# A change to a kernel

A Trainium2 kernel in raw Bass. Each change is traced through the code before it is run; then its result is given, and at the end why.

## The inputs

From the reference program:

~~~python
D_MODEL = 1024
BATCH = 1
SEQ = 512
DEPTH = 1
CHUNK = 64
Q_BLOCK = 128
CONV_DIM = D_MODEL // 2
CONV_WIDTH = 3
N_HEADS = 8
NOPE_DIM = 64
ROPE_DIM = 32
V_DIM = 64
Q_LORA = 384
KV_LORA = 256
ROPE_THETA = 10000.0
D_FF = 2816
PLE_DIM = 256
EPS = 1e-6
QK_DIM = NOPE_DIM + ROPE_DIM
SPLIT_SIZES = (CONV_DIM, CONV_DIM, CONV_DIM, Q_LORA, KV_LORA, ROPE_DIM, D_MODEL, D_MODEL)
N_IN = CONV_DIM * 3 + Q_LORA + KV_LORA + ROPE_DIM + 2 * D_MODEL
DEPTH_2 = 2
N_MIXERS = 3
EXPAND = 2
D_INNER = EXPAND * D_MODEL
GLA_HEADS = 4
GLA_DK = D_MODEL // GLA_HEADS
GLA_DV = D_INNER // GLA_HEADS
GLA_RANK = 16
GLA_GATE_NORM = 16.0
GLA_CHUNK = 64
DSA_HEADS = 16
DSA_HEAD_DIM = D_INNER // DSA_HEADS
IDX_HEADS = 8
IDX_DIM = 64
TOPK_MAX = 256
ATTN_SCALE = DSA_HEAD_DIM ** -0.5
INDEX_SCALE = (IDX_HEADS ** -0.5) * (IDX_DIM ** -0.5)
CONV_WIDTH_2 = 31
ROPE_THETA_2 = 500000.0
DSA_ROT_DIM = DSA_HEAD_DIM // 4
IDX_ROT_DIM = IDX_DIM // 4
ALPHA = (2 * DEPTH_2) ** 0.25
NORM_EPS = 1e-5
def setup_inputs(seed=0):
    out = dict(first_inputs(seed))
    for name, value in second_inputs(seed + 1).items():
        if name != "x":
            out[name + "_2"] = value
    return out
def setup_inputs(seed=0):
    import zlib
    import numpy as np
    out = dict(_drawn_inputs(seed))
    spreads = {}
    factors = {'g_q_lat': 8.0,
     'g_kv_lat': 7.359,
     'b_ffn_conv': 7.149,
     'gla_b_a_2': 7.194,
     'gla_gn_g_2': 8.0}
    for name, (base, spread) in spreads.items():
        noise = np.random.default_rng([zlib.crc32(name.encode()), seed]).standard_normal(out[name].shape)
        drawn = base * np.exp(spread * noise) if base else spread * noise
        out[name] = __import__('jax').numpy.asarray(drawn.astype(out[name].dtype))
    for name, factor in factors.items():
        out[name] = (out[name] * factor).astype(out[name].dtype)
    return out
~~~

## The kernel

This version passes the check below. Parts that the changes do not touch are left out, as marked.

~~~python
import numpy as np
from contextlib import ExitStack
import concourse.bass as bass
from concourse import mybir
F32 = mybir.dt.float32
F32R = mybir.dt.float32r
I32 = mybir.dt.int32
U32 = mybir.dt.uint32
ACT = mybir.ActivationFunctionType
ALU = mybir.AluOpType
P = 128
T = 512
# ... lines 13 to 20 left out
JF = DFF // P
HJ = JF // 2
# ... lines 23 to 39 left out
EARLY_HALF, LATE_HALF = slice(0, T // 2), slice(T // 2, T)
SEVEN = 7
STAGES = [("lat", 6), ("attn", NH - 2 + 3 * JC + 2), ("mix", 3 * KD), ("wo", KD), ("res1", 1),
          ("up0", 2 * HJ), ("down0", 12), ("up1", 2 * HJ), ("down1", 12),
# ... lines 44 to 158 left out
def build(nc, ins, out):
    ctx = ExitStack()
    with ctx:
# ... lines 162 to 214 left out
        f_hi, f_lo = pair(0, HJ)
# ... lines 216 to 238 left out
        def seven_tokens(t, k):
            x = ((op_hi[:, k], op_lo[:, k]) if t == 0 else (op_hi[:, 4 + k], op_lo[:, 4 + k]) if t in (3, 5) else
                 (apart_hi[:, k], apart_lo[:, k]) if t in (1, 4) else (mixed_hi[:, k], mixed_lo[:, k]))
            some = LATE_HALF if t in (4, 5, 6) else EARLY_HALF
# ... lines 243 to 249 left out
        def kept_late(m):
            return fx[:, 8, LATE_HALF if m % 2 else EARLY_HALF]
# ... lines 252 to 261 left out
        down_third_hi = half_tiles(r2, 22, 2)
        down_mixed_hi, down_mixed_lo = whole_tiles(r2, 28, 4), whole_tiles(area, 4, 4)
        def down_third_lo(k):
            return (spare_mask, spare_reset)[k // 2][:, LATE_HALF if k % 2 else EARLY_HALF]
# ... lines 266 to 281 left out
        def down_tokens(t, k):
            if t == 4:
                return down_third_hi[:, k], down_third_lo(k)
            x = (f_hi[:, k], f_lo[:, k]) if t in (0, 1) else (f_hi[:, 4 + k], f_lo[:, 4 + k]) if t in (3, 5) else (down_mixed_hi[:, k], down_mixed_lo[:, k])
            some = LATE_HALF if t in (1, 5, 6) else EARLY_HALF
# ... lines 287 to 289 left out
        def down_kept_late(g):
            return fx[:, 4, LATE_HALF if g % 2 else EARLY_HALF]
# ... lines 292 to 295 left out
        def down_apart_tokens(k):
            return ps[2 * (k % 2)]
        def down_mixed_tokens(k):
            return ps[2 * (k % 2) + 1]
        PAIRS = KD // 2
# ... lines 301 to 404 left out
        S = {}
# ... lines 406 to 428 left out
        stage("tmix", 1,
              ["e0", "l0", "y0", "e1", "l1", "y1", "apart0", "mixed0", "e2", "y2", "l2", "apart1", "mixed1", "e3", "y3", "l3", "apart2", "mixed2", "apart3", "mixed3"],
              sum([[f"t{n}{x[1]}" for n in (3, 1, 2, 4)] if x[0] == "t" else [f"lapart{x[1]}", f"lmixed{x[1]}"] for x in TOKEN_ORDER], []),
# ... lines 432 to 450 left out
        for half in (0, 1):
            stage(f"up{half}", HJ, ["g0", "ge", "v0", "hi"],
# ... lines 453 to 457 left out
            late = 5 - half
            stage(f"tdown{half}", 1, [x for i in range(HJ) for x in (
                      ([f"{n}{i - late - 1}" for n in ("first", "third", "mixed")] if 0 <= i - late - 1 < 4 else [])
                      + ([f"x{i}"] if i < 4 else [f"y{i - 4}"] if i < 8 else []) + ([f"l{i - late}"] if 0 <= i - late < 4 else []))],
                  [x for i in range(HJ) for x in (
                      ([f"l{n}{i - late - 1}" for n in ("first", "third", "mixed")] if 0 <= i - late - 1 < 4 else [])
                      + ([f"t{n}{i - late}" for n in (3, 1, 2, 4)] if 0 <= i - late < 4 else []))], [])
# ... lines 465 to 549 left out
        def ple_stage(name, t):
            first = ["g0", "g1", "hi0", "g2", "hi1", "t0", "g3", "hi2", "t1", "hi3", "t2", "t3"]
            late = [x for m in range(4, KD) for x in (f"g{m}", f"hi{m}", f"t{m}")]
            if t:
                stage(name, 1, first + late,
# ... lines 555 to 628 left out
        def _(sp):
# ... lines 630 to 696 left out
            early, late = C0["mla_bias"], C0["inv_freq"]
            sp.dma_start(cst[:, 0:early], ins["consts"][:, 0:early]).then_inc(cst_in, 16)
            sp.dma_start(cst[:, late:], ins["consts"][:, late:]).then_inc(cst_in, 16)
# ... lines 700 to 703 left out
            sp.dma_start(cst[:, early:late], ins["consts"][:, early:late]).then_inc(cst_rest, 16)
# ... lines 705 to 967 left out
        def _(pe):
# ... lines 969 to 1232 left out
            def gate_pair(m):
                both, early, late = both_bank[:, EARLY_HALF], apart_bank[:, EARLY_HALF], apart_bank[:, LATE_HALF]
                seven(m, 0, both, start=True)
                seven(m, 1, late, start=True)
# ... lines 1237 to 1242 left out
                seven(m, 5, late, stop=True)
# ... lines 1244 to 1267 left out
            early, late = [(k, k) for k in range(KD - 1)], [(KD - 1, KD - 1)]
# ... lines 1269 to 1274 left out
            blocks(ps[0][:, :], u % 2, late, mix_hi, mix_lo, start=False).then_inc(unit_done, 1)
            blocks(ps[1][:, :], (u + 1) % 2, early[2:] + late, mix_hi, mix_lo, start=False).then_inc(unit_done, 1)
# ... lines 1277 to 1337 left out
            for half in (0, 1):
# ... lines 1339 to 1341 left out
                if half:
# ... lines 1343 to 1348 left out
                    with pe.Fori(0, (HJ - 1) // 2) as i:
# ... lines 1350 to 1354 left out
                else:
# ... lines 1356 to 1360 left out
                    for blk in range(4, HJ):
# ... lines 1362 to 1368 left out
                pe.wait_ge(up_d.sem, up_d.at("lo", HJ - 2))
# ... lines 1370 to 1385 left out
                def down_rest(g, out, first, start):
                    for k in range(3):
                        if g == PAIRS * half and first == 0 and k == 2:
                            pe.wait_ge(up_d.sem, up_d.at("lo", HJ - 1))
# ... lines 1390 to 1395 left out
                for j in DOWN:
                    g = PAIRS * half + j
                    both, early, late = down_both[:, EARLY_HALF], down_apart[:, EARLY_HALF], down_apart[:, LATE_HALF]
# ... lines 1399 to 1403 left out
                    down_seven(g, 1, late, start=True)
# ... lines 1405 to 1410 left out
                    down_seven(g, 5, late)
# ... lines 1412 to 1676 left out
            def ln_blockwise(u0, name):
                a, d = S[name]["act"], S[name]["dve"]
                n = len(ln_tiles(name))
                late = [(n - 2) % 3, (n - 1) % 3]
                columns = [3 - sum(late), 3, *late]
                for c in range(4):
                    s = (u0 + c) % 2
                    pe.wait_ge(split_ready, u0 + c + 1)
                    for kk in range(2):
                        k = 2 * c + kk
                        pe.wait_ge(a.sem, a.at(f"hi{k}"))
                        for m in columns:
                            if k == 0 and m in late:
                                pe.wait_ge(a.sem, a.at(f"e{6 + late.index(m)}"))
# ... lines 1691 to 1928 left out
        def _(act):
# ... lines 1930 to 2110 left out
            ta, td, tz = enter(act, "act", "tmix", (), "attn")
            load_p(ins["p"])
            def tokens_in(j):
                if j >= 2:
                    act.wait_ge(td.sem, td.at(f"t4{j - 2}"))
                ta.done(act.activation(upper_early(j), h[:, j, EARLY_HALF], ACT.Copy, scale=gcol("g_mix_pre", j)), f"e{j}")
            def tokens_late(j):
                if j != 1:
                    act.wait_ge(*((d.sem, d.at("gb0")), None, (td.sem, td.at("lmixed0")), (d.sem, d.at("gb1")))[j])
                ta.done(act.activation(apart_tokens(j)[:, EARLY_HALF], h[:, j, LATE_HALF], ACT.Copy, scale=gcol("g_mix_pre", j)), f"l{j}")
            def tokens_lower(j):
                ta.done(act.activation(lower_tokens(j), h[:, 4 + j], ACT.Copy, scale=gcol("g_mix_pre", 4 + j)), f"y{j}")
            def tokens_high(j):
                for x, ready, o, src in (("apart", "t2", apart_hi[:, j], apart_tokens(j)), ("mixed", "t4", mixed_hi[:, j], mixed_tokens(j))):
                    act.wait_ge(td.sem, td.at(f"{ready}{j}"))
                    hi(ta, f"{x}{j}", o, src[:, :])
# ... lines 2127 to 2133 left out
            def seven_high(m, t):
# ... lines 2135 to 2141 left out
                elif first:
                    act.wait_ge(td.sem, td.total)
# ... lines 2144 to 2170 left out
            for m in GATED:
# ... lines 2172 to 2184 left out
                seven_kept("k2", m, 2, kept_both[:, LATE_HALF], both)
                mixed_high(m - 2)
                seven_kept("k5", m, 3, kept_late(m), apart_bank[:, LATE_HALF])
# ... lines 2188 to 2237 left out
            for half in (0, 1):
                name = f"up{half}"
                a, d, z = enter(act, "act", name, after="down0" if half else "res1")
                ta, td, tz = enter(act, "act", f"tdown{half}", (), "down0" if half else "res1")
                down_a, late, base = S[f"down{half}"]["act"], 5 - half, PAIRS * half
                def down_tokens_high(k):
                    for x, ready, o, src in (("first", "t2", f_hi[:, k, LATE_HALF], down_apart_tokens(k)[:, EARLY_HALF]),
                                             ("third", "t2", down_third_hi[:, k], down_apart_tokens(k)[:, LATE_HALF]),
                                             ("mixed", "t4", down_mixed_hi[:, k], down_mixed_tokens(k)[:, :])):
                        act.wait_ge(td.sem, td.at(f"{ready}{k}"))
                        hi(ta, f"{x}{k}", o, src)
                def down_seven_high(g, t):
                    if t in (0, 1):
                        act.wait_ge(*(down_product(g - 1, 4 + t) if g > base else (unit_done, down_unit(base) - 1)))
# ... lines 2252 to 2255 left out
                    elif g > base:
                        act.wait_ge(*down_product(g - 1, 6 if t == 2 else 3))
                    else:
                        act.wait_ge(td.sem, td.total)
# ... lines 2260 to 2266 left out
                def ffn_conv(i, n, banks):
                    x, blk = "gv"[n], i + (half * HJ + n * JF)
                    act.wait_ge(d.sem, d.at(x, i))
                    if n and i:
                        act.wait_ge(d.sem, d.at("pr", i - 1))
                    a.done(act.activation(fx[:, 5 + n, :], ps[banks + n][:, :], ACT.Identity, bias=gcol("b_ffn_conv", blk),
                                          scale=gcol("conv_ffn_w", blk + 4 * JF)), f"{x}0")
                    if n == 0:
                        act.wait_ge(d.sem, d.at("g2", i))
                        a.done(act.activation(ps[banks][:, :], fx[:, 5, :], ACT.Gelu_apprx_tanh), "ge")
                def down_kept_in(name, g, t, o, x):
                    act.wait_ge(*down_product(g, t))
                    down_a.done(act.activation(o, x, ACT.Copy), f"{name}{g - base}")
                def ffn_high(i, banks):
                    act.wait_ge(d.sem, d.at("pr", i))
                    if i < 8:
                        o, name = (down_upper(i), f"x{i}") if i < 4 else (down_lower(i - 4), f"y{i - 4}")
                        if i >= 6:
                            act.wait_ge(td.sem, td.at(f"t4{i - 6}"))
                        ta.done(act.activation(o, ps[banks + 1][:, :], ACT.Copy), name)
                    hi(a, "hi", f_hi[:, i], ps[banks + 1][:, :])
                for i in range(HJ):
                    banks = up_bank(half, i)
                    if 0 <= i - late - 1 < 4:
                        down_tokens_high(i - late - 1)
                    if i == HJ - 1:
                        for t in range(4):
                            down_seven_high(base, t)
                    ffn_conv(i, 0, banks)
                    if i == HJ - 1:
                        enter(act, "act", f"down{half}", (), f"tdown{half}")
                        down_kept_in("k1", base, 0, down_kept[:, EARLY_HALF], down_both[:, EARLY_HALF])
                    ffn_conv(i, 1, banks)
                    if i < HJ - 1:
                        ffn_high(i, banks)
                    if 0 <= i - late < 4:
                        k = i - late
                        if k >= 2:
                            act.wait_ge(td.sem, td.at(f"lmixed{k - 2}"))
                        ta.done(act.activation(down_apart_tokens(k)[:, EARLY_HALF], down_upper(k)[:, LATE_HALF], ACT.Copy), f"l{k}")
# ... lines 2307 to 2314 left out
                down_seven_high(base, 4)
                for j in DOWN:
                    g = base + j
# ... lines 2318 to 2321 left out
                    down_kept_in("k2", g, 2, down_kept[:, LATE_HALF], down_both[:, EARLY_HALF])
# ... lines 2323 to 2326 left out
                    down_kept_in("k5", g, 3, down_kept_late(g), down_apart[:, LATE_HALF])
                    if j == 0:
                        act.wait_ge(up_d.sem, up_d.at("pr", HJ - 1))
                        hi(up_a, "hi", f_hi[:, HJ - 1], ps[5][:, :])
# ... lines 2331 to 2750 left out
        def _(dve):
            def lo(steps, name, o, src, high):
                steps.done(dve.tensor_tensor(o, src, high.bitcast(F32), ALU.subtract), name)
# ... lines 2754 to 2759 left out
            def sync(steps, name, i=0):
                dve.wait_ge(steps.sem, steps.at(name, i))
# ... lines 2762 to 3076 left out
            ta, td, tz = enter(dve, "dve", "tmix", (), "attn")
            def gate_scaled(m, ready_a, ready_b):
                banks = (apart_bank, both_bank) if m != 1 else (ps[4], ps[5])
                for g, x, bank, ready in zip("ab", gate_tiles(m), banks, (ready_a, ready_b)):
# ... lines 3081 to 3094 left out
            def tokens_mixed(j):
                early, lower, apart, mixed = upper_early(j), lower_tokens(j), apart_tokens(j), mixed_tokens(j)
                sync(ta, f"y{j}")
                sync(ta, f"l{j}")
                td.done(dve.tensor_tensor(apart[:, LATE_HALF], lower[:, LATE_HALF], apart[:, EARLY_HALF], ALU.subtract), f"t3{j}")
                td.done(dve.tensor_tensor(apart[:, EARLY_HALF], apart[:, EARLY_HALF], early, ALU.subtract), f"t1{j}")
                sync(td, f"t1{j}")
                td.done(dve.tensor_tensor(mixed[:, EARLY_HALF], apart[:, LATE_HALF], early, ALU.add), f"t2{j}")
                sync(td, f"t2{j}")
                td.done(dve.tensor_tensor(mixed[:, LATE_HALF], lower[:, EARLY_HALF], mixed[:, EARLY_HALF], ALU.subtract), f"t4{j}")
            def tokens_low(j):
                for x, o_lo, src, o_hi in (("apart", apart_lo[:, j], apart_tokens(j), apart_hi[:, j]), ("mixed", mixed_lo[:, j], mixed_tokens(j), mixed_hi[:, j])):
                    sync(ta, f"{x}{j}")
                    lo(td, f"l{x}{j}", o_lo, src[:, :], o_hi)
            def seven_sum(m, n):
                before = parts_before(m, 4)
                if n == 0 and m == GATED[0]:
                    sync(td, "lmixed3")
# ... lines 3113 to 3134 left out
            for m in GATED:
                seven_sum(m, 0)
                seven_sum(m, 1)
                if m > GATED[0]:
                    gate_scaled(m - 1, (d.sem, d.at(f"g{m - 1}")), product_done(m - 1, 6))
                seven_low(m, 1)
                seven_sum(m, 2)
                seven_low(m, 2)
                seven_sum(m, 3)
                seven_low(m, 4)
                mix_both(m - 2)
                seven_low(m, 5)
                dve.wait_ge(*product_done(m, 4))
                sync(a, f"k5{m}")
                add(d, f"u{m}", both_bank[:, LATE_HALF], both_bank[:, EARLY_HALF], kept_late(m))
                mix_low(m - 2)
                dve.wait_ge(*product_done(m, 5))
                sync(a, f"k2{m}")
                add(d, f"g{m}", apart_bank[:, :], apart_bank[:, :], kept_both)
            mix_both(KD - 2)
            mix_low(KD - 2)
            gate_scaled(KD - 1, (d.sem, d.at(f"g{KD - 1}")), product_done(KD - 1, 6))
            mix_both(KD - 1)
            mix_low(KD - 1)
            def split_p(a, d, o_hi=p_hi, o_lo=p_lo, raws=p_raw):
                for n in range(2):
                    sync(a, f"ph{n}")
                    lo(d, f"pl{n}", o_lo[:, n], raws[n], o_hi[:, n])
            a, d, z = enter(dve, "dve", "wo")
            d.done(dve.tensor_copy(ones_r, ones), "ones")
            split_p(a, d, p_early_hi, p_early_lo)
            for m in range(1, KD):
                sync(a, f"sq{m}")
                if m > 1:
                    sync(d, f"v{m - 1}")
                add(d, f"v{m}", ps[7][:, :] if m < KD - 1 else acc, sqs(m), sqs(0) if m == 1 else ps[7][:, :])
            a, d, z = enter(dve, "dve", "res1", ())
            def res1_sum(m):
                if m >= 2:
                    sync(a, f"sq{m - 2}")
                stt(d, f"sc{m}", res_tile(m), fbuf[:, m], gcol("g_mix_post", m), ps[6][:, :], ALU.mult, ALU.mult)
                sync(d, f"sc{m}")
                add(d, f"h{m}", res_tile(m), res_tile(m), h[:, m])
            def res1_low(m):
                sync(a, f"hi{m}")
                stt(d, f"lo{m}", op_lo[:, m], res_tile(m), gcol("g_ffn_pre", m), op_hi[:, m].bitcast(F32), ALU.mult, ALU.subtract)
            def res1_squares(m):
                sync(a, f"sq{m}")
                if m > 1:
                    sync(d, f"w{m - 1}")
                add(d, f"w{m}", ps[5][:, :] if m < KD - 1 else acc, sqs(m), sqs(0) if m == 1 else ps[5][:, :])
            sync(a, "sqrt")
            d.done(dve.reciprocal(ln_column(4), ln_column(4)), "rs")
            sync(z, "root")
            for m in range(0, KD, 2):
                res1_sum(m)
                res1_sum(m + 1)
                res1_low(m)
                res1_low(m + 1)
                if m > 2:
                    res1_squares(m - 2)
                if m:
                    res1_squares(m - 1)
            res1_squares(KD - 2)
            res1_squares(KD - 1)
            sync(a, "sqrt2")
            d.done(dve.reciprocal(row_column(6), ln_column(3)), "rs2")
            sync(d, "rs2")
            row_high(d, "2", row_column(6))
            row_low(d, "2", row_column(6))
            row_rows(d, z, "2", "res1", 6)
            for half in (0, 1):
                name = f"up{half}"
                a, d, z = enter(dve, "dve", name, after="down0" if half else "res1")
                ta, td, tz = enter(dve, "dve", f"tdown{half}", (), "down0" if half else "res1")
                late, base = 5 - half, PAIRS * half
                def down_tokens_mixed(k):
                    upper, lower, apart, mixed = down_upper(k), down_lower(k), down_apart_tokens(k), down_mixed_tokens(k)
                    sync(ta, f"l{k}")
                    td.done(dve.tensor_tensor(apart[:, LATE_HALF], lower[:, LATE_HALF], apart[:, EARLY_HALF], ALU.subtract), f"t3{k}")
                    td.done(dve.tensor_tensor(apart[:, EARLY_HALF], apart[:, EARLY_HALF], upper[:, EARLY_HALF], ALU.subtract), f"t1{k}")
                    sync(td, f"t1{k}")
# ... lines 3217 to 3228 stand in the diff
                        dve.wait_ge(*gate_landed(down_unit(g) + 1))
                        dve.wait_ge(lower_in, 16 * (g + 1))
                        if g == base:
                            dve.wait_ge(td.sem, td.total)
                    elif n == 1:
                        dve.wait_ge(down_sum, 4 * g + 1)
                    if g or n >= 2:
                        dve.wait_ge(down_low, 4 * g + n - 2 + 1 if n >= 2 else 4 * g)
                    o, x, y = ((ps[2], down_quarter(g, 1, 0), down_quarter(g, 1, 1)), (ps[3], ps[2][:, :], down_quarter(g, 0, 0)),
                               (ps[2], down_quarter(g, 0, 0), down_quarter(g, 1, 0)), (ps[3], down_quarter(g, 0, 1), ps[3][:, :]))[n]
                    dve.tensor_tensor(o[:, :], x, y, ALU.subtract if n else ALU.add).then_inc(down_sum, 1)
                def down_seven_low(g, t):
                    hi, lo = down_flat(g, t)
                    dve.wait_ge(down_hi, SEVEN * g + t + 1)
                    dve.tensor_tensor(lo, down_source(g, t), hi.bitcast(F32), ALU.subtract).then_inc(down_low, 1)
                def ffn_scaled(i, n, banks):
                    dve.wait_ge(unit_done, U0[name] + (4 if half == 0 and i < 2 else 2 * i + n + 1))
                    mul(d, "gv"[n], ps[banks + n][:, :], ps[banks + n][:, :], rs)
                def ffn_conv(i, n, banks):
                    x, c, y = "gv"[n], ps[banks + n], fx[:, 5 + n, :]
                    blk = i + (half * HJ + n * JF)
                    sync(a, f"{x}0", i)
                    stt(d, f"{x}1", y[:, 1:T], c[:, 0:T - 1], gcol("conv_ffn_w", blk + 2 * JF), y[:, 1:T], ALU.mult, ALU.add)
                    sync(d, f"{x}1", i)
                    stt(d, f"{x}2", y[:, 2:T], c[:, 0:T - 2], gcol("conv_ffn_w", blk), y[:, 2:T], ALU.mult, ALU.add)
                def ffn_product(i, banks):
                    sync(d, "v2", i)
                    sync(a, "ge", i)
                    mul(d, "pr", ps[banks + 1][:, :], ps[banks][:, :], fx[:, 6, :])
                def ffn_low(i, banks):
                    sync(a, "hi", i)
                    lo(d, "lo", f_lo[:, i], ps[banks + 1][:, :], f_hi[:, i])
                for i in range(HJ):
                    banks = up_bank(half, i)
                    if i == HJ - 1:
                        down_seven_sum(base, 0)
                        down_seven_sum(base, 1)
# ... lines 3266 to 3284 stand in the diff
                    ra, rd, rz = enter(dve, "dve", "rope", (), "up0")
                    pos, magic = ps[4][:, :], 1.5 * 2 ** 23
                def rope_angles():
                    rd.done(dve.tensor_copy(pos, rope_cos[:, 1].bitcast(I32)), "pos")
                    sync(rd, "pos")
                    for n in range(2):
                        rd.done(dve.tensor_scalar(later_angle(n), pos, const("inv_freq")[:, 1 + n:2 + n], None, ALU.mult), f"ang{n}")
                    for n in range(2):
                        sync(rd, f"ang{n}")
                        rd.done(dve.tensor_scalar(later_turns(n), later_angle(n), 1.0 / (2 * np.pi), magic, ALU.mult, ALU.add), f"turn{n}")
                def rope_reduced(step):
                    for n in range(2):
                        sync(rd, f"red{step}{n}" if step else f"whole{n}")
                        stt(rd, f"red{step + 1}{n}", later_angle(n), later_turns(n), -TURN[step], later_angle(n), ALU.mult, ALU.add)
                def rope_whole():
                    for n in range(2):
                        sync(rd, f"turn{n}")
                        rd.done(dve.tensor_scalar(later_turns(n), later_turns(n), magic, None, ALU.subtract), f"whole{n}")
                    rope_reduced(0)
                def rope_clipped():
                    rope_reduced(2)
                    for n in range(2):
                        sync(rd, f"red3{n}")
                        rd.done(dve.tensor_scalar(later_angle(n), later_angle(n), PI, -PI, ALU.min, ALU.max), f"clip{n}")
                def rope_signed():
                    for n in range(2):
                        sync(ra, f"abs{n}")
                        rd.done(dve.tensor_scalar(later_turns(n), later_turns(n), -1.0, np.pi / 2, ALU.mult, ALU.add), f"quarter{n}")
                    for n in range(2):
                        sync(ra, f"sin{n}")
                        rd.done(dve.tensor_scalar(rope_sin[:, 1 + n, :], rope_sin[:, 1 + n, :], const("sign")[:, 1 + n:2 + n], None, ALU.mult), f"sin{n}")
                    split_p(ra, rd)
                name = f"down{half}"
                a, d, z = enter(dve, "dve", name, after=f"up{half}")
                def down_squares(m):
                    sync(a, f"sq{m}")
                    if m > 1:
                        sync(d, f"v{m - 1}")
                    add(d, f"v{m}", ps[6][:, :] if m < KD - 1 else acc, sqs(m), sqs(0) if m == 1 else ps[6][:, :])
                def down_tail_sum(g):
                    m = 2 * (g - base) + 1
                    dve.wait_ge(unit_done, down_unit(g) + 3)
                    sync(d, f"e{m}")
                    add(d, f"f{m}", fbuf[:, m], fbuf[:, m], down_tail[:, :])
                for j in DOWN:
                    g = base + j
                    if j:
                        down_seven_sum(g, 3)
                        down_seven_low(g, 4)
                        down_tail_sum(g - 1)
                        down_seven_low(g, 5)
                        if half:
                            if j > 1:
                                down_squares(2 * j - 2)
                            down_squares(2 * j - 1)
                    dve.wait_ge(*down_product(g, 4))
                    sync(a, f"k5{j}")
                    add(d, f"u{j}", down_both[:, LATE_HALF], down_both[:, EARLY_HALF], down_kept_late(g))
                    if j < DOWN[-1]:
                        down_seven_sum(g + 1, 0)
                        down_seven_sum(g + 1, 1)
                    if half == 0 and j == 0:
                        rope_angles()
                    elif half == 0 and j == 1:
                        rope_whole()
                    elif half == 0 and j == 2:
                        rope_reduced(1)
                    elif half == 0:
                        rope_clipped()
                    dve.wait_ge(down_first, g + 1)
                    sync(a, f"k2{j}")
                    if half:
                        add(d, f"g{j}", down_apart[:, :], down_apart[:, :], down_kept)
                        sync(d, f"g{j}")
                        add(d, f"f{2 * j}", fbuf[:, 2 * j], fbuf[:, 2 * j], down_apart[:, :])
                        dve.wait_ge(*down_product(g, 6))
                        add(d, f"e{2 * j + 1}", fbuf[:, 2 * j + 1], fbuf[:, 2 * j + 1], down_both[:, :])
                    else:
                        add(d, f"f{2 * j}", fbuf[:, 2 * j], down_apart[:, :], down_kept)
                        dve.wait_ge(*down_product(g, 6))
                        d.done(dve.tensor_copy(fbuf[:, 2 * j + 1], down_both[:, :]), f"e{2 * j + 1}")
                    if j < DOWN[-1]:
                        down_seven_low(g + 1, 1)
                        down_seven_sum(g + 1, 2)
                        down_seven_low(g + 1, 2)
                down_tail_sum(base + DOWN[-1])
# ... lines 3371 to 3884 left out
def weight_units(a):
# ... lines 3886 to 3938 left out
    for half in range(2):
        first = half * HJ
# ... lines 3941 to 3943 left out
        for j in range(first, (half + 1) * HJ):
            put(col(w, j * P))
            put(col(w, DFF + j * P))
        down = a["w_ffn_down"][0][half * HJ * P:(half + 1) * HJ * P]
# ... lines 3948 to 4046 left out
~~~

## The check

Each version is built for the chip and then run in the instruction-level simulator with its race detector on. The run must end, and the outputs must be finite and agree with the reference within bounds. A version can fail by a data race, a semaphore race, a deadlock, NaN or inf, wrong values, a read of memory that it has not written, or a refusal by the build. The simulator fills memory that was never written with NaN and refuses most reads of bytes that still belong to an earlier tile.

## Change 1, to the kernel above

~~~diff
--- before.py
+++ after.py
@@ -3217,12 +3217,14 @@
                     td.done(dve.tensor_tensor(mixed[:, EARLY_HALF], apart[:, LATE_HALF], upper[:, EARLY_HALF], ALU.add), f"t2{k}")
                     sync(td, f"t2{k}")
                     td.done(dve.tensor_tensor(mixed[:, LATE_HALF], lower[:, EARLY_HALF], mixed[:, EARLY_HALF], ALU.subtract), f"t4{k}")
-                def down_tokens_low(k):
+                def down_apart_low(k):
                     for x, o_lo, src, o_hi in (("first", f_lo[:, k, LATE_HALF], down_apart_tokens(k)[:, EARLY_HALF], f_hi[:, k, LATE_HALF]),
-                                               ("third", down_third_lo(k), down_apart_tokens(k)[:, LATE_HALF], down_third_hi[:, k]),
-                                               ("mixed", down_mixed_lo[:, k], down_mixed_tokens(k)[:, :], down_mixed_hi[:, k])):
+                                               ("third", down_third_lo(k), down_apart_tokens(k)[:, LATE_HALF], down_third_hi[:, k])):
                         sync(ta, f"{x}{k}")
                         lo(td, f"l{x}{k}", o_lo, src, o_hi)
+                def down_mixed_low(k):
+                    sync(ta, f"mixed{k}")
+                    lo(td, f"lmixed{k}", down_mixed_lo[:, k], down_mixed_tokens(k)[:, :], down_mixed_hi[:, k])
                 def down_seven_sum(g, n):
                     if n == 0:
                         dve.wait_ge(*gate_landed(down_unit(g)))
@@ -3266,19 +3268,22 @@
                         down_seven_low(base, 1)
                         down_seven_sum(base, 2)
                         down_seven_low(base, 2)
-                    for n in range(2):
-                        ffn_scaled(i, n, banks)
-                        if n and i == HJ - 1:
-                            down_seven_sum(base, 3)
-                        ffn_conv(i, n, banks)
+                    ffn_scaled(i, 0, banks)
+                    if 0 <= i - late - 1 < 4:
+                        down_apart_low(i - late - 1)
+                    ffn_conv(i, 0, banks)
+                    ffn_scaled(i, 1, banks)
+                    if 0 <= i - late - 1 < 4:
+                        down_mixed_low(i - late - 1)
+                    elif i == HJ - 1:
+                        down_seven_sum(base, 3)
+                    ffn_conv(i, 1, banks)
                     if i == HJ - 1:
                         down_seven_low(base, 4)
                     ffn_product(i, banks)
                     if i == HJ - 1:
                         down_seven_low(base, 5)
                     ffn_low(i, banks)
-                    if 0 <= i - late - 1 < 4:
-                        down_tokens_low(i - late - 1)
                     if 0 <= i - late < 4:
                         down_tokens_mixed(i - late)
                 if half == 0:
~~~

### Trace

1. The diff, hunk by hunk.
- Hunk 1: `down_tokens_low(k)` is split into `down_apart_low(k)` (steps `lfirst{k}`, `lthird{k}`) and `down_mixed_low(k)` (`lmixed{k}`). Operands are unchanged: PSUM `ps[2*(k%2)]` and `ps[2*(k%2)+1]`, `f_hi/f_lo[:, k, LATE_HALF]`, `down_third_hi`, `down_third_lo(k)`, `down_mixed_hi/lo`. Semaphores: `ta`, `td` of `tdown{half}`.
- Hunk 2: the `n` loop is unrolled. `down_apart_low(i-late-1)` comes after `ffn_scaled(i, 0)`, and `down_mixed_low` after `ffn_scaled(i, 1)`. `down_seven_sum(base, 3)` becomes an `elif`. The old call after `ffn_low` is removed.

2. Indices. D_FF = 2816 gives JF = 22 and HJ = 11, so i = 0..10.
- Half 0: late = 5. `down_tokens_mixed(k)` runs at i = 5..8, the lows at i = 6..9.
- Half 1: late = 4. The mixes run at i = 4..7, the lows at i = 5..8.
- At i = 10, `i-late-1` is 4 or 5, outside the range. The `elif` is therefore reached, and `down_seven_sum(base, 3)` keeps its place between `ffn_scaled(10, 1)` and `ffn_conv(10, 1)`.

3. Do the `td` counts still match the `stage` list? Per i the list holds `lfirst, lthird, lmixed` of `i-late-1`, then `t3, t1, t2, t4` of `i-late`. The new code issues `lfirst`, `lthird`, later `lmixed`, and `down_tokens_mixed` at the end of the trip. For half 0: t·0 is 1–4, l·0 is 5–7, t·1 is 8–11, and so on up to l·3 at 26–28. The order is as listed. The `up` steps `g, g1, g2, v, v1, v2, pr, lo` also keep their relative order, so `d.at(...)` names the same instructions.

4. Can the earlier waits close a cycle? ACT in trip i, with k = i-late-1, begins with `down_tokens_high(k)`, which waits on `t2{k}` (twice) and `t4{k}`. DVE issues those at the end of trip i-1, after `sync(ta, f"l{k}")`.
- Half 0, i = 6, k = 0: DVE's `sync(ta, "first0")` needs ACT's first `hi` of trip 6. That needs `t20` from DVE's trip 5, already issued. ACT then waits on `d.at("g", 6)`, which DVE issued before `down_apart_low`. `mixed0` precedes ACT's `ffn_conv(6, 0)`, so `down_mixed_low` waits on nothing later than `g0`, which DVE already awaited.
- Half 0, i = 7: `l2` waits for `lmixed0` from trip 6. `y2` (i ≥ 6) waits for `t4{i-6}` = `t41`, from DVE's trip 6. Both lie behind.
- Half 0, i = 10: ACT's `act.wait_ge(td.sem, td.total)` needs `lmixed3` from trip 9, now issued earlier.
- Half 1, i = 5 to 8: the same pattern one trip sooner. `t40` for `y2` at i = 6 comes from trip 4.
Every new wait points to an ACT instruction whose own waits are met by DVE's previous trip, so no cycle forms.

5. Are the reads covered? `lfirst{k}` reads `apart[:, EARLY_HALF]` (written by `t1{k}`) and `f_hi[:, k, LATE_HALF]` (written by ACT `first{k}`). `sync(ta, "first{k}")` covers the second directly, and the first through ACT's wait on `t2{k}`, which is behind `sync(td, f"t1{k}")`. `lthird` reads `t3`'s half; the count for `t1` includes `t3`. `lmixed` is covered through `mixed{k}` and `t4{k}`. These waits moved with their instructions.

6. Which waits no longer stand in front of the lows? Previously the lows followed `sync(a, "g0")`, `"v0"`, `"ge"`, `"hi"` of trip i and both `unit_done` waits. Now `down_apart_low` has only the first `unit_done` wait of trip i and the waits of trip i-1 in front of it. The writes need testing against older users of their bytes.
- `f_lo[:, k, LATE_HALF]`: the last writer is `ffn_low(k)` in trip k, at least five trips back. `sync(d, "v2", i-1)` in `ffn_product` waits for a count beyond `lo` of trip k.
- For half 1 the readers from `down0` are behind `enter(..., "tdown1", (), "down0")`. PE reads of `down_tokens` for this half belong to the down products, after the `up` loop.
- `spare_mask`, `spare_reset` and `whole_tiles(area, 4, 4)`: their definitions are left out. The `up` units use weights and `op_hi`, `op_lo`, and no printed line ties these tiles to trip i's matmuls or to `fx[:, 5]`, `fx[:, 6]`.

7. PSUM bank conflict? The Trainium skill, page "PSUM — Partial Sum Buffer", states that two engines on one bank and quadrant at once collide, even read against read and at disjoint columns. `lfirst{k}` reads bank `2*(k%2)` after `first{k}` has completed. ACT's next instruction, `third{k}`, reads `down_apart_tokens(k)[:, LATE_HALF]` of the same bank, and its only wait is `t2{k}`, already met. So the wait written inside `down_apart_low` does not separate them.

8. What separated them before? In the old order the lows came after `ffn_conv` with `sync(a, "g0", i)` and after `sync(a, "hi", i)`. Those ACT instructions are issued after `third{k}` and `mixed{k}`; the same page calls the ScalarE queue strict FIFO. All three ACT reads were therefore behind when `lfirst` started. In the new order, DVE's instructions before `lfirst{k}` are `ffn_scaled(i, 0)`, waiting on `unit_done` only, and `sync(ta, "first{k}")`. The latest ACT step known to DVE is `first{k}`. Nothing orders `third{k}` against `lfirst{k}`.

9. By numbers, half 0, i = 6, k = 0. ACT issues `first0` (reads `ps[0][:, 0:256]`), then `third0` (reads `ps[0][:, 256:512]`). On completion of `first0`, DVE's wait is released and `lfirst0` reads `ps[0][:, 0:256]`, while ACT runs `third0` on `ps[0]`. Both index `ps[0]` over all its partitions; `ps[...]` at 512 fp32 columns is one 2 KiB bank. `unit_done` for i = 6, n = 0 needs `U0 + 13`, a PE count that does not depend on `third0`. The pair recurs for k = 1..3 on `ps[2]`, `ps[0]`, `ps[2]`, and in half 1.

10. Remaining places.
- `lthird{k}` waits for `third{k}`, after which ACT is on bank `2*(k%2)+1`, a different bank.
- `lmixed{k}` follows `sync(a, "g0", i)` and `sync(ta, "mixed{k}")`. ACT's next touch of that bank is `mixed{k+2}`, behind `t4{k+2}`.
- ACT's write `l{k+2}` into the apart bank waits for `lmixed{k}`, a count that includes `lfirst` and `lthird`.
- `up_bank` is left out; its relation to banks 0–3 cannot be traced.
- No new operand, tile or semaphore appears, so the build has nothing new to refuse.

11. Weighing. Counts, values and liveness hold (steps 2–5). The one fault is the unordered pair `lfirst{k}` on DVE and `third{k}` on ACT in one PSUM bank, first at half 0, i = 6, on `ps[0]`. The missing order is present on every schedule, since the removed placement behind `sync(a, "hi", i)` was what supplied it. Both accesses are reads of disjoint columns, and how the detector treats such a pair the Trainium skill does not say; it does class the pair as a collision. The forecast is a PSUM bank conflict reported as a data race.

Verdict before the run: it fails with a data race (chance of passing: 22 in 100).

### Result

The version failed with a data race.

~~~text
PsumBankConflict: PSUM bank conflict (core 0): DVE READ(bank0) and the earlier Activation READ(bank0) both use PSUM bank 0, partitions 0-31, and nothing orders them: the earlier instruction is Activation instruction #367 and engine DVE is only synchronized with Activation instructions through #366.
Prior Instruction I-11766 : ACT Activation wait:S[dve_tdown0]>=31 out=[dt.float32r@r2_set+11264:[[16384, 128], [1, 256]]] in=[dt.float32@bank0_set+256:[[512, 128], [1, 256]], 0, 1, 0] func=ActivationFunctionType.Copy  update:S[act_tdown0]++1
Current Instruction I-14760 : DVE TensorTensor wait:S[act_tdown0]>=32 out=[dt.float32r@r2_set+5888:[[16384, 128], [1, 256]]] in=[dt.float32@bank0_set:[[512, 128], [1, 256]], dt.float32@r2_set+256:[[16384, 128], [1, 256]]] op=AluOpType.subtract  update:S[dve_tdown0]++1
~~~

## Trying a fix

Steps 7 to 9 found this fault. `act_tdown0` >= 32 is DVE's wait for `first0`, Activation #366; the unordered read of bank 0 is `third0`, #367, which itself waits for `dve_tdown0` >= 31. The repair must put `lfirst{k}` behind `third{k}`.

~~~diff
--- before.py
+++ after.py
@@ -3221,5 +3221,5 @@
                     for x, o_lo, src, o_hi in (("first", f_lo[:, k, LATE_HALF], down_apart_tokens(k)[:, EARLY_HALF], f_hi[:, k, LATE_HALF]),
                                                ("third", down_third_lo(k), down_apart_tokens(k)[:, LATE_HALF], down_third_hi[:, k])):
-                        sync(ta, f"{x}{k}")
+                        sync(ta, f"third{k}")
                         lo(td, f"l{x}{k}", o_lo, src, o_hi)
                 def down_mixed_low(k):
~~~

Waiting for `third{k}` raises the count of `lfirst0` to 33 and still covers `first{k}`, which ACT issues just before. ACT then moves to the `mixed{k}` bank, so both reads of the apart bank are separated. No cycle arises, since `third{k}` needs only `t2{k}` from DVE's previous trip. No step count changes. The remaining risk is a conflict through left-out lines, such as `up_bank` or the users of the spare tiles, that the first report hid. Chance of passing: 88 in 100.

The patched version passed the check.

The pass confirms that waiting for `third{k}` removes the reported conflict and that no step count or wait breaks. It does not settle what a chip does, as the patched version was not run on one. The patch cures the fault and gives up only the overlap of `lfirst{k}` with `third{k}`, which was the collision; the earlier placement of the lows stays. The forecast's doubt about `up_bank` and the spare tiles concerned left-out lines. The "must" in front of the patch is too strict: the bank rule asks only that one of the two reads be ordered after the other, and putting `lfirst{k}` second is the order that the patch chose.

## Why change 1 failed

The rule is in the message and in the Trainium skill, "PSUM — Partial Sum Buffer": two engines on one bank and quadrant at once collide, read against read and at disjoint columns included. Before the change, `sync(a, "hi", i)` in `ffn_low` stood in front of the lows and names an ACT instruction issued after `third{k}`. By that page, a chip would raise `PSUM_COLLISION` and could return wrong reads when the two overlap.

The trace in hindsight. Steps 7 to 9 decided it, and they hold.

Step 4 is false at "i = 7: ... `y2` (i ≥ 6) waits for `t4{i-6}` = `t41`": at i = 7 the step is `y3`; `y2` is at i = 6 and waits for `t40`. The finding is unaffected. Step 10's `mixed{k+2}` and `l{k+2}` exist only for k = 0 and 1, since k runs from 0 to 3; for k = 2 and 3 the step names no later ACT access to those banks.

Step 3's counts are list positions: `t20` is third, and the message shows 31, an offset of 28 from left-out lines.

Steps 6 and 10 rested on left-out `spare_mask`, `spare_reset` and `up_bank`; the pass of the patched version shows no checker fault there. Step 11's doubt is settled: the detector reports read against read. Its words "The missing order is present on every schedule" say the reverse of what holds: the order is absent on every schedule. It also names only `sync(a, "hi", i)` as what supplied the order; `sync(a, "g0", i)`, which step 8 names as well, already supplied it.

To carry over. When an instruction that reads or writes PSUM is moved, check that every access by another engine to the same bank and quadrant is still ordered before it or after it, not only the instruction that produced its operand. Two reads of disjoint columns in one bank and quadrant by two engines still need an order.
